# A change to a kernel

A Trainium2 kernel in Tile. Each change is traced through the code before it is run; then its result is given, and at the end why.

## The inputs

From the reference program:

~~~python
D_MODEL = 1024
BATCH = 1
SEQ = 512
DEPTH = 1
MEM_LEN = 256
D_MIX = D_MODEL
D_DIFF = D_MIX // 2
D_HGRN = D_MIX // 4
D_XMEM = D_MIX // 4
H_DIFF = 4
DH_DIFF = D_DIFF // (2 * H_DIFF)
H_HGRN = 4
DK_HGRN = D_HGRN // H_HGRN
H_XMEM = 4
DH_XMEM = D_XMEM // H_XMEM
D_IN_PROJ = 3 * D_DIFF + 5 * D_HGRN + D_XMEM
Q_BLOCK = 128
HGRN_CHUNK = 16
N_EXPERTS = 32
TOP_K = 4
D_EXPERT = D_MODEL
SWIGLU_ALPHA = 1.702
SWIGLU_LIMIT = 7.0
MOE_BLOCK = 256
NORM_EPS = 1e-5
kernel_name = "hybrid_diffattn_hgrn2_memxattn_moe_encoder"
_first_inputs = setup_inputs
_narrow_inputs = setup_inputs
~~~

The reference program's inputs, by name, type and shape:

~~~text
x: float32 [1, 512, 1024]
mem: float32 [1, 256, 1024]
w_in: float32 [1, 1024, 3072]
lam_q1: float32 [1, 64]
lam_k1: float32 [1, 64]
lam_q2: float32 [1, 64]
lam_k2: float32 [1, 64]
diff_norm_w: float32 [1, 128]
hgrn_lb_fwd: float32 [2, 256]
hgrn_lb_bwd: float32 [2, 256]
hgrn_norm_w: float32 [1, 256]
w_mem_kv: float32 [1, 1024, 512]
w_o: float32 [1, 1024, 1024]
ln1_g: float32 [1, 1024]
ln1_b: float32 [1, 1024]
router_w: float32 [1, 1024, 32]
router_b: float32 [1, 32]
w_gate_up: float32 [1, 32, 1024, 2048]
b_gate_up: float32 [1, 32, 2048]
w_down: float32 [1, 32, 1024, 1024]
b_down: float32 [1, 32, 1024]
ln2_g: float32 [1, 1024]
ln2_b: float32 [1, 1024]
~~~

## The kernel

This version passes the check below. Parts that the changes do not touch are left out, as marked.

~~~python
import math
from contextlib import ExitStack
import concourse.bass as bass
import concourse.tile as tile
from concourse import mybir
from concourse.bass import ds
from concourse._compat import with_exitstack
F32 = mybir.dt.float32
F32R = mybir.dt.float32r
BF16 = mybir.dt.bfloat16
I32 = mybir.dt.int32
U32 = mybir.dt.uint32
AF = mybir.ActivationFunctionType
OP = mybir.AluOpType
AX = mybir.AxisListType
PSUM = bass.MemoryType.PSUM
DRAM = bass.MemoryType.DRAM
T, D, P = 512, 1024, 128
NT, KD = T // P, D // P
E, TOPK = 32, 4
BIG = 8192
# ... lines 22 to 27 stand in the diff
EPS = 1e-5
@with_exitstack
def tile_encoder_layer(ctx: ExitStack, tc: tile.TileContext, a, out, dbg=None, stage=9):
    nc = tc.nc
    dbg = dbg or {}
    def dump(name, ap):
        if name in dbg:
            nc.sync.dma_start(dbg[name], ap)
    def raw_ap(t, off, dims):
        return bass.AP(tensor=t.tensor, offset=t.offset + off, ap=dims)
    def rsqrt_newton(y, v, tmp, scale=1.0, one=True):
        nc.vector.tensor_scalar(tmp, v, scale, EPS, op0=OP.mult, op1=OP.add)
        nc.vector.tensor_scalar(v, v, -0.5 * scale, -0.5 * EPS, op0=OP.mult, op1=OP.add)
        nc.vector.tensor_scalar(tmp.bitcast(I32), tmp.bitcast(I32), 1, None, op0=OP.logical_shift_right)
        nc.vector.tensor_scalar(y.bitcast(I32), tmp.bitcast(I32), -1.0, float(0x5f3759df), op0=OP.mult, op1=OP.add)
        for _ in range(3):
            if one:
                nc.vector.scalar_tensor_tensor(tmp, y, y, v, op0=OP.mult, op1=OP.mult)
            else:
                nc.vector.tensor_mul(tmp, y, y)
                nc.vector.tensor_mul(tmp, tmp, v)
            nc.vector.scalar_tensor_tensor(y, tmp, 1.5, y, op0=OP.add, op1=OP.mult)
    def layer_norm(row, w, gb):
        nc.vector.bn_aggr(w[:, 12:14], w[:, 0:12].rearrange("p (c s) -> p c s", s=6))
        rsqrt_newton(w[:, 15:16], w[:, 13:14], w[:, 16:17])
        nc.vector.scalar_tensor_tensor(row, row, w[:, 12:13], gb[:, 0, :], op0=OP.subtract, op1=OP.mult)
        nc.vector.scalar_tensor_tensor(row, row, w[:, 15:16], gb[:, 1, :], op0=OP.mult, op1=OP.add)
    cst = ctx.enter_context(tc.tile_pool(name="cst", bufs=1))
    dram = ctx.enter_context(tc.tile_pool(name="dram", bufs=1, space=DRAM))
    right, late, mid, left = ExitStack(), ExitStack(), ExitStack(), ExitStack()
    ab = right.enter_context(tc.tile_pool(name="ab", bufs=1, side="right"))
# ... lines 59 to 62 left out
    ps = psx.enter_context(tc.tile_pool(name="ps", bufs=1, space=PSUM))
    def s8(name, shape, dt=F32):
        return ab.tile(shape, dt, name=name, tag="s8", bufs=6)
    def x8(name, shape, dt=F32):
        return lx.tile(shape, dt, name=name, tag="x8", bufs=3)
    def s4(name, shape, dt=F32):
        return ab.tile(shape, dt, name=name, tag="s4", bufs=7)
    def x4(name, shape, dt=F32):
        return lx.tile(shape, dt, name=name, tag="x4", bufs=2)
    def t2(name):
        return ab.tile([P, T], F32, name=name, tag="t2", bufs=5)
    def bank(shape, name="gen"):
        return ps.tile(shape, F32, name=name, tag="gen", bufs=gen)
    M = 256
    ms = s8("ms", [P, KD, M])
    def chunk(c, pool=None, bufs=3, first=False):
        res = []
        pool = pool or pa
        for u in range(2):
            if first:
                nc.sync.dma_start(ms[:, 4 * u:4 * u + 4, :], a["memT"][4 * u:4 * u + 4].rearrange("k p t -> p k t"))
            r = (s4("raw", [P, 4, 256]) if c == 13 else
                 pool.tile([P, 4, 256], F32, name="raw", tag="raw", bufs=3 if bufs == 3 else 1))
            nc.sync.dma_start(r, a["wp"][c][:, 1024 * u:1024 * u + 1024].rearrange("p (k n) -> p k n", k=4))
            res.append([r, pool, bufs])
# ... lines 88 to 91 left out
    def split(w, us=(0, 1)):
        for i in us:
            r, pool, bufs = w[i]
            wh = pool.tile([P, 4, 256], F32R, name="wh", tag="wh", bufs=bufs)
            wl = pool.tile([P, 4, 256], F32R, name="wl", tag="wl", bufs=bufs)
            split_into(wh, wl, r)
            w[i] = (wh, wl)
        return w
    def split_into(wh, wl, r):
        nc.scalar.activation(wh, r, AF.Copy)
        nc.vector.tensor_sub(wl, r, wh.bitcast(F32))
    y_dram = dram.tile([T * TOPK, D], F32, name="y_dram")
    def clear():
        zero = s4("zero", [P, D])
        nc.gpsimd.memset(zero, 0.0)
        for i in range(T * TOPK // P):
            nc.sync.dma_start(raw_ap(y_dram, i * P * D, [[D, P], [1, D]]), zero)
            yield
    clears = clear()
    w12 = chunk(12, first=True)
    w13 = chunk(13)
    xr = []
    for i in range(2):
        xr.append(s8("xr", [P, 4, T]))
        nc.sync.dma_start(xr[i], a["xT"][4 * i:4 * i + 4].rearrange("k p t -> p k t"))
# ... lines 117 to 119 left out
    ident = cst.tile([P, P], F32, name="ident")
    nc.vector.tensor_scalar(ident, pj, 0.0, None, op0=OP.is_equal)
    before = lx.tile([P, P], BF16, name="before")
    nc.vector.tensor_scalar(before, pj, 0.0, None, op0=OP.is_gt)
    rws = lx.tile([P, KD, 2, E], F32, name="rws")
    nc.gpsimd.dma_start(rws[:, :, 1, :], raw_ap(a["router_w"], 0, [[E, P], [P * E, KD], [1, E]]))
    rbias = lx.tile([P, E], F32, name="rbias")
    nc.gpsimd.dma_start(rbias, raw_ap(a["router_b"], 0, [[0, P], [1, E]]))
    lnT = lx.tile([P, 2, KD], F32, name="lnT")
    nc.gpsimd.dma_start(lnT, a["ln1T"])
    one1 = ab.tile([P, P], F32, name="one1")
    nc.vector.memset(one1, 1.0)
    lamv = t2("lamv")[:, 0:256].rearrange("p (a b) -> p a b", a=4)
    for i, n in enumerate(("lam_q1", "lam_k1", "lam_q2", "lam_k2")):
        nc.gpsimd.dma_start(lamv[:, i, :], raw_ap(a[n], 0, [[0, P], [1, 64]]))
    lbr = ab.tile([P, 2, 4], F32, name="lbr")
    for i, n in enumerate(("hgrn_lb_fwd", "hgrn_lb_bwd")):
        for r in range(2):
            nc.gpsimd.dma_start(lbr[64 * i:64 * i + 64, r, :], raw_ap(a[n], 256 * r, [[1, 64], [64, 4]]))
    nw = ab.tile([P, 3], F32, name="nw")
    nc.gpsimd.dma_start(nw[:, 0:1], raw_ap(a["diff_norm_w"], 0, [[1, P], [1, 1]]))
    nc.gpsimd.dma_start(nw[:, 1:3], raw_ap(a["hgrn_norm_w"], 0, [[1, P], [P, 2]]))
    xh = px.tile([P, KD, T], F32R, name="xh", tag="xh", bufs=1)
    xl = px.tile([P, KD, T], F32R, name="xl", tag="xl", bufs=1)
    def split_x(ks):
        for k in ks:
            src = xr[k // 4][:, k % 4, :]
            nc.scalar.activation(xh[:, k, :], src, AF.Copy)
            nc.vector.tensor_sub(xl[:, k, :], src, xh[:, k, :].bitcast(F32))
    def three(p, xh, xl, wh, wl, first, last=False):
        nc.tensor.matmul(p, xh, wh, start=first, stop=False)
        nc.tensor.matmul(p, xl, wh, start=False, stop=False)
        nc.tensor.matmul(p, xh, wl, start=False, stop=last)
    def chan(w, j, xh=xh, xl=xl, n=T):
        p = ps.tile([P, T], F32, name="mm", tag="mm", bufs=MM)
        s = slice(j * P, (j + 1) * P)
        for k in range(KD):
# ... lines 157 to 160 left out
            nc.tensor.matmul(p[:, :n], wl[:, c, s], xh[:, k, :], start=False, stop=(k == KD - 1))
        return p
    def tok(w, tt, xh=xh, xl=xl, p=None):
        p = ps.tile([P, 2, 256], F32, name="mm", tag="mm", bufs=MM) if p is None else p
        for i in range(2):
            s = slice((tt + i) * P, (tt + i + 1) * P)
            for k in range(KD):
# ... lines 168 to 171 left out
                nc.tensor.matmul(p[:, i, :], xh[:, k, s], wl[:, c, :], start=False, stop=(k == KD - 1))
        return p
    s12 = lx.tile([P, 2, E], F32, name="s12")
    def router_sums():
        for c in range(2):
            nc.vector.tensor_mul(rws[:, :, c, :], rws[:, :, 1, :], lnT[:, c, :].unsqueeze(2).to_broadcast([P, KD, E]))
        p = bank([P, 2 * E])
        for k in range(KD):
            nc.tensor.matmul(p, one1, rws[:, k].rearrange("p c e -> p (c e)"), start=(k == 0), stop=(k == KD - 1))
# ... lines 181 to 184 left out
    mh, ml = s8("mh", [P, KD, M], F32R), s8("ml", [P, KD, M], F32R)
    with tc.manual_schedule(engines={e.engine for e in (nc.tensor, nc.vector, nc.scalar)}):
        pk = [ps.tile([P, T], F32, name="mm", tag="mm", bufs=MM) for j in range(2)]
        for u in range(2):
            k4 = slice(4 * u, 4 * u + 4)
            split_into(mh[:, k4, :], ml[:, k4, :], ms[:, k4, :])
            wh, wl = split(w12, (u,))[u]
            for j in range(2):
                s = slice(j * P, (j + 1) * P)
# ... lines 194 to 198 left out
        for j in range(2):
            nc.scalar.activation(mkT[:, j, :], pk[j][:, 0:M], AF.Copy)
# ... lines 201 to 233 left out
    def proj_tok(c, dst, d0=0, fn=AF.Copy):
        w = split(chunk(c))
        for tt in (0, 2):
# ... lines 237 to 312 left out
    def levels():
# ... lines 314 to 318 left out
        for l in range(6):
            m = 1 << l
            Kz = s8("Kz", [P, 4, T])
            for i in range(2):
                nc.scalar.activation(halves(Kz, m)[:, :, i, :], halves(K, m)[:, :, i, :], AF.Copy,
                                     scale=kmask[:, i:i + 1])
# ... lines 325 to 337 left out
    def hgrn_head(h):
# ... lines 339 to 362 left out
        for i in range(2):
            base = own[:, 0:T]
            dst = bass.AP(tensor=base.tensor, offset=base.offset + i * T + (1 - i) * P,
# ... lines 366 to 379 left out
        for tt in range(NT):
# ... lines 381 to 397 left out
    def diff_scores(h, qt):
# ... lines 399 to 403 left out
        for m in range(2):
# ... lines 405 to 409 left out
            nc.vector.tensor_tensor_reduce(out=e, in0=p, in1=bias[0][:, o:o + T], op0=OP.add, op1=OP.max,
                                           scale=1.0, scalar=-3.0e38, accum_out=st[:, m:m + 1])
# ... lines 412 to 504 left out
    for i in range(n + lag + 2):
# ... lines 506 to 511 left out
        if 0 <= i - 2 < n:
            h, qt = units[i - 2]
            diff_transpose(h, qt, es.pop(i - 2))
            if qt == NT - 1:
                diff_values(h)
                rms(catd[:, :, h, :], 128, slice(4 * h, 4 * h + 4))
# ... lines 518 to 529 left out
    ps = psx.enter_context(tc.tile_pool(name="ps2", bufs=1, space=PSUM, reuse_waits="tile"))
    pb1 = mid.enter_context(tc.tile_pool(name="pb1", bufs=1, reuse_waits="tile"))
    wos = [split(chunk(14 + c, pb1, 4)) for c in range(2)]
    cTh = px.tile([P, KD, T], F32R, name="cTh", tag="xh", bufs=1)
    cTl = px.tile([P, KD, T], F32R, name="cTl", tag="xl", bufs=1)
    def cat_t(k):
        p = bank([P, NT, P])
        for tt in range(NT):
            src = (catd[:, tt, k, :] if k < 4 else catg[:, tt, (k - 4) * P:(k - 3) * P] if k < 6 else
                   catm[:, tt, 2 * (k - 6):2 * (k - 6) + 2, :].rearrange("p h d -> p (h d)"))
            nc.tensor.transpose(p[:, tt, :], src, ident)
        pf = p.rearrange("p a b -> p (a b)")
        sc = dnw if k < 4 else nw[:, 1 + k - 4:2 + k - 4] if k < 6 else 1.0
        nc.scalar.activation(cTh[:, k, :], pf, AF.Copy, scale=sc)
        nc.vector.scalar_tensor_tensor(cTl[:, k, :], pf, sc, cTh[:, k, :].bitcast(F32), op0=OP.mult, op1=OP.subtract)
# ... lines 545 to 547 left out
    gb = x8("gb", [P, 2, D])
    nc.scalar.dma_start(gb[:, 0, :], raw_ap(a["ln1_g"], 0, [[0, P], [1, D]]))
    nc.scalar.dma_start(gb[:, 1, :], raw_ap(a["ln1_b"], 0, [[0, P], [1, D]]))
    hs = []
    for i in range(2):
        hs.append(x8("hs", [P, 2, D]))
        nc.scalar.dma_start(hs[i], raw_ap(a["x"], 2 * i * P * D, [[D, P], [P * D, 2], [1, D]]))
    lnt = cst.tile([P, NT, 20], F32, name="lnt")
    h_dram = dram.tile([T, D], F32, name="h_dram")
# ... lines 557 to 573 left out
    wrow = cst.tile([P, KD], F32, name="wrow")
    nc.gpsimd.iota(wrow, pattern=[[P, KD]], base=0, channel_multiplier=1, allow_small_or_imprecise_dtypes=True)
    wrow2 = cst.tile([P, KD], F32, name="wrow2")
    nc.gpsimd.tensor_scalar(wrow2, wrow, 2.0, None, op0=OP.mult)
    cur = cst.tile([P, 1], F32, name="cur")
    nc.vector.memset(cur, 0.0)
    posm = cst.tile([P, NT, E], F32, name="posm")
    R = cst.tile([P, NT, E, 3], F32, name="R")
    sel = cst.tile([P, NT, E], BF16, name="sel")
    hT, rt_w = {}, {}
    def transposed(tt, u):
        if u == 0:
            hT[tt] = x4("hT", [P, KD, P])
        p = bank([P, 4, P])
        for k in range(4):
            nc.tensor.transpose(p[:, k, :], hs[tt // 2][:, tt % 2, (4 * u + k) * P:(4 * u + k + 1) * P], ident)
        nc.scalar.activation(hT[tt][:, 4 * u:4 * u + 4, :], p, AF.Copy)
    def statistics(tt):
        w = lnt[:, tt, :]
        nc.vector.bn_aggr(w[:, 12:14], w[:, 0:12].rearrange("p (c s) -> p c s", s=6))
        rsqrt_newton(w[:, 15:16], w[:, 13:14], w[:, 16:17])
        nc.vector.tensor_scalar(w[:, 18:19], w[:, 12:13], -1.0, None, op0=OP.mult)
        nc.vector.tensor_mul(w[:, 17:18], w[:, 18:19], w[:, 15:16])
    def normed(tt):
        ht, w = hs[tt // 2][:, tt % 2, :], lnt[:, tt, :]
        nc.scalar.activation(ht[:, 512:D], ht[:, 512:D], AF.Identity, bias=w[:, 17:18], scale=w[:, 15:16])
        nc.gpsimd.tensor_mul(ht[:, 512:D], ht[:, 512:D], gb[:, 0, 512:D])
        nc.gpsimd.tensor_add(ht[:, 512:D], ht[:, 512:D], gb[:, 1, 512:D])
        nc.vector.scalar_tensor_tensor(ht[:, 0:512], ht[:, 0:512], w[:, 12:13], gb[:, 0, 0:512],
                                       op0=OP.subtract, op1=OP.mult)
        nc.vector.scalar_tensor_tensor(ht[:, 0:512], ht[:, 0:512], w[:, 15:16], gb[:, 1, 0:512],
                                       op0=OP.mult, op1=OP.add)
        nc.gpsimd.dma_start(h_dram[tt * P:(tt + 1) * P, :], ht)
    b3 = [P, TOPK, E]
    def over_k(dst, t):
        nc.vector.tensor_reduce(dst, t.rearrange("p k e -> p e k"), axis=AX.X, op=OP.add)
    def best_four(tt):
        p = bank([P, E])
        for k in range(KD):
            nc.tensor.matmul(p, hT[tt][:, k, :], rws[:, k, 0, :], start=(k == 0), stop=(k == KD - 1))
# ... lines 614 to 616 left out
        nc.vector.scalar_tensor_tensor(lg, s12[:, 0, :], lnt[:, tt, 18:19], p, op0=OP.mult, op1=OP.add)
        nc.vector.scalar_tensor_tensor(lg, lg, lnt[:, tt, 15:16], s12[:, 1, :], op0=OP.mult, op1=OP.add)
# ... lines 619 to 621 left out
        nc.vector.tensor_scalar(sm[:, 0:1], best[:, 0:1], -1.0, None, op0=OP.mult)
# ... lines 623 to 630 left out
    def positions(tt):
# ... lines 632 to 636 left out
        nc.vector.scalar_tensor_tensor(posm[:, tt, :], p, 1.0, dense, op0=OP.add, op1=OP.mult)
        nc.vector.tensor_scalar(posm[:, tt, :], posm[:, tt, :], -1.0, None, op0=OP.add)
    def gates(tt):
        eq, _, g4, sm = rt_w[tt]
        nc.vector.reciprocal(sm[:, 1:2], sm[:, 1:2])
        nc.vector.tensor_scalar(g4, g4, sm[:, 1:2], None, op0=OP.mult)
        nc.vector.tensor_mul(eq[:, 1], eq[:, 0], g4.unsqueeze(2).to_broadcast(b3))
        over_k(R[:, tt, :, 2], eq[:, 1])
        nc.vector.tensor_mul(eq[:, 1], eq[:, 0], ik.unsqueeze(2).to_broadcast(b3))
        over_k(R[:, tt, :, 1], eq[:, 1])
        nc.vector.tensor_scalar(R[:, tt, :, 1], R[:, tt, :, 1], itok[:, 1, tt:tt + 1], None, op0=OP.add)
        nc.vector.tensor_copy(R[:, tt, :, 0], itok[:, 0, tt:tt + 1].to_broadcast([P, E]))
    def counts():
        p = bank([P, E])
        for tt in range(NT):
# ... lines 652 to 668 left out
    def places(tt):
        if tt == 0:
            x0.extend(ps.tile([P, 4, P], F32, name="x0", tag="x0", bufs=2) for i in range(2))
        o = o0[tt] = lx.tile([P, P], F32, name="o0", tag="o0", bufs=2)
        nc.vector.tensor_tensor(o, islot, posm[:, tt, 0:1].to_broadcast([P, P]), op=OP.is_equal)
    def rows_of_first(tt, u):
        o = o0[tt]
        for k in range(4 * u, 4 * u + 4):
            nc.tensor.matmul(x0[k // 4][:, k % 4, :], hs[tt // 2][:, tt % 2, k * P:(k + 1) * P], o,
                             start=(tt == 0 and k % 4 == 0), stop=(tt == NT - 1 and k % 4 == 3))
    right.close()
    MR, MO = 7, 4
    F = D
    WGU = a["w_gate_up"].rearrange("l e d f -> (l e d) f")
    mb = ctx.enter_context(tc.tile_pool(name="mb", bufs=1, side="right", reuse_waits="tile"))
    mr = ctx.enter_context(tc.tile_pool(name="mr", bufs=1, side="right", reuse_waits="tile"))
    pb2 = mid.enter_context(tc.tile_pool(name="pb2", bufs=1, side="right", reuse_waits="tile"))
# ... lines 686 to 692 stand in the diff
        if isinstance(r, tuple):
            for c in range(2):
                nc.sync.dma_start(r[c], src[:, c, :])
        else:
            nc.sync.dma_start(r.rearrange("p (c f) -> p c f", c=2), src)
        return r
    for c in (16, 17):
        r = raw_mr()
        nc.sync.dma_start(r, a["wp"][c])
        wos.append([[r[:, 1024 * u:1024 * u + 1024].rearrange("p (k n) -> p k n", k=4), pb2, 4] for u in range(2)])
    braw = raw_mr()
    BB = ((0, 2 * F, a["b_gate_up"]), (64, F, a["b_down"]))
    for r, n, src in BB:
        for i in range(2):
            nc.scalar.dma_start(braw[r + 32 * i:r + 32 * i + 32, 0:n], raw_ap(src, 0, [[n, E], [1, n]]))
    early = {("gu", 0, k): load("gu", 0, k, raw_mr()) for k in range(4)}
    for c in (("gu", 0, 4), ("gu", 1, 0)):
        early[c] = load(*c, raw_mr())
    bb = mb.tile([P, 2 * F], F32R, name="bb")
    def biases():
        for r, n, _ in BB:
            nc.scalar.activation(bb[r:r + 64, 0:n], braw[r:r + 64, 0:n], AF.Copy)
            lo = slice(r + 32, r + 64)
            nc.gpsimd.tensor_sub(bb[lo, 0:n], braw[lo, 0:n], bb[lo, 0:n].bitcast(F32))
        early["gu", 1, 1] = load("gu", 1, 1, raw_mr())
    ps_o = {}
    def w_o(tt, c2):
        p = ps_o[tt, c2] = ps.tile([P, 2, 256], F32, name="mm", tag="mm", bufs=MM)
        for i in range(2):
            for j, k in enumerate(korder):
                wh, wl = wos[2 * c2 + i][k // 4]
                c = k % 4
                s = slice(tt * P, (tt + 1) * P)
                nc.tensor.matmul(p[:, i, :], cTh[:, k, s], wh[:, c, :], start=(j == 0), stop=False)
                nc.tensor.matmul(p[:, i, :], cTl[:, k, s], wh[:, c, :], start=False, stop=False)
                nc.tensor.matmul(p[:, i, :], cTh[:, k, s], wl[:, c, :], start=False, stop=(j == KD - 1))
    def resid(tt, c2):
        p, ht = ps_o.pop((tt, c2)), hs[tt // 2][:, tt % 2, :]
        s = slice(c2 * 512, c2 * 512 + 512)
        nc.vector.scalar_tensor_tensor(ht[:, s], ht[:, s], ALPHA, p.rearrange("p a b -> p (a b)"),
                                       op0=OP.mult, op1=OP.add)
        nc.vector.bn_stats(lnt[:, tt, 6 * c2:6 * c2 + 6], ht[:, s])
# ... lines 735 to 784 left out
    mo = ctx.enter_context(tc.tile_pool(name="mo", bufs=1, side="right", reuse_waits="tile"))
    def whigh(r):
        wh, wl = (mo.tile([P, 2 * F], F32R, name="w" + n, tag="w" + n, bufs=3) for n in "hl")
        r = [(t, wh[:, F * i:F * i + t.shape[1]], wl[:, F * i:F * i + t.shape[1]])
             for i, t in enumerate(r if isinstance(r, tuple) else (r,))]
        for t, h, _ in r:
            nc.scalar.activation(h, t, AF.Copy)
# ... lines 792 to 796 left out
    def wsplit(r):
        return wlow(whigh(r))
    xg2 = [mo.tile([P, D], F32, name="xg%d" % i) for i in range(2)]
    for t in xg2:
        nc.gpsimd.memset(t, 0.0)
    def raw_mo(i):
        last = i >= MO - 2
        return mo.tile([P, 2 * F], F32, name="wr", tag="wr%d" % last, bufs=2 if last else MO - 2)
    for k in range(MO):
        if k == MO - 2:
            early["gu", 0, 0] = [wsplit(early["gu", 0, 0])]
        early["gu", 1, k + 2] = load("gu", 1, k + 2, raw_mo(k))
# ... lines 809 to 815 left out
    split1 = {1: whigh(early["gu", 0, 1])}
    best_four(3)
    normed(3)
    split1[2] = whigh(early["gu", 0, 2])
# ... lines 820 to 831 left out
    late.close()
    mz = ctx.enter_context(tc.tile_pool(name="mz", bufs=1, reuse_waits="tile"))
    WGU2 = a["w_gate_up"].rearrange("l e d (c f) -> (l e d c) f", c=2)
    WDN = a["w_down"].rearrange("l e f d -> (l e f) d")
    hi, lo = (mz.tile([P, KD, P], F32R, name="xT0" + n, tag="xT0" + n, bufs=1) for n in "hl")
    for u in range(2):
        s = slice(4 * u, 4 * u + 4)
        nc.scalar.activation(hi[:, s, :], x0[u], AF.Copy)
        nc.vector.tensor_sub(lo[:, s, :], x0[u], hi[:, s, :].bitcast(F32))
    xT = {0: (hi, lo)}
    order.__exit__(None, None, None)
# ... lines 843 to 854 stand in the diff
            nc.tensor.matmul(p[:, 0:3], oh[:, tt, :], rcols(tt), start=(tt == 0), stop=(tt == NT - 1))
        r = mz.tile([P, 2], F32, name="slot", tag="slot" + z, bufs=6)
        it, iy = (mz.tile([P, 1], I32, name="slot" + n, tag="slot" + n + z, bufs=6) for n in "ty")
        itf, g = r[:, 0:1], r[:, 1:2]
        nc.vector.tensor_scalar(itf, p[:, 0:1], float(BIG), None, op0=OP.add)
        nc.vector.tensor_copy(it, itf)
        nc.vector.tensor_scalar(iy, p[:, 1:2], float(BIG), None, op0=OP.add)
        nc.vector.tensor_copy(g, p[:, 2:3])
        return it, iy, g, itf
    def tpair(name):
        return tuple(mz.tile([P, KD, P], F32R, name=name + n, tag=name + n, bufs=1) for n in "hl")
    def thalf(src, dst, u):
        (hi, lo), s = dst, slice(4 * u, 4 * u + 4)
        p = mp.tile([P, 4, P], F32, name="pt", tag="pt", bufs=2)
        for k in range(4):
            nc.tensor.transpose(p[:, k, :], src[:, (4 * u + k) * P:(4 * u + k + 1) * P], ident)
        nc.scalar.activation(hi[:, s, :], p, AF.Copy)
        nc.vector.tensor_sub(lo[:, s, :], p, hi[:, s, :].bitcast(F32))
    def tsplit(src, name):
        dst = tpair(name)
        for u in range(2):
            thalf(src, dst, u)
        return dst
    def gather(it, i):
        xg = xg2[i % 2]
        nc.gpsimd.indirect_dma_start(out=xg, out_offset=None, in_=h_dram[:, :],
                                     in_offset=bass.IndirectOffsetOnAxis(ap=it[:, :1], axis=0),
                                     bounds_check=T - 1, oob_is_err=False)
# ... lines 883 to 905 stand in the diff
        return mp.tile([P, 2, 512], F32, name="yy", tag="yy", bufs=1)
    def gate(p):
        pv = p.rearrange("p b (f u) -> p (b f) u", u=2)
        glu = mz.tile([P, F], F32, name="glu", tag="glu", bufs=1)
        nc.vector.tensor_scalar(glu, pv[:, :, 0], 7.0, None, op0=OP.min)
        return glu
    def sigmoid(glu):
        sg = mz.tile([P, F], F32, name="sg", tag="sg", bufs=1)
        nc.scalar.activation(sg, glu, AF.Sigmoid, scale=1.702)
        return sg
    def linear(p):
        pv = p.rearrange("p b (f u) -> p (b f) u", u=2)
        lin = mz.tile([P, F], F32, name="lin", tag="lin", bufs=1)
        nc.vector.tensor_scalar(lin, pv[:, :, 1], 7.0, -7.0, op0=OP.min, op1=OP.max)
        return lin
    def act(glu, sg, lin, eng):
        eng.tensor_mul(glu, glu, sg)
        nc.vector.scalar_tensor_tensor(glu, lin, 1.0, glu, op0=OP.add, op1=OP.mult)
        return glu
    def flat(p):
        return p.rearrange("p a b -> p (a b)")
    def banks(p):
        return [p[:, b, :] for b in range(p.shape[1])]
    def store(p, iy, g):
        y = mz.tile([P, D], F32, name="y", tag="y", bufs=2)
        nc.scalar.activation(y, p, AF.Copy, scale=g)
        scatter(y, iy)
    def keep(p, g, tags, bufs):
        h, l = (mz.tile([P, D], F32R, name=t, tag=t, bufs=bufs) for t in tags)
        s = [slice(512 * b, 512 * b + 512) for b in range(2)]
        for b in range(2):
            nc.scalar.activation(h[:, s[b]], p[b], AF.Copy, scale=g)
        for b in range(2):
            nc.vector.scalar_tensor_tensor(l[:, s[b]], p[b], g, h[:, s[b]].bitcast(F32), op0=OP.mult, op1=OP.subtract)
# ... lines 940 to 943 left out
    def onehot(match):
        o = mz.tile([P, P], F32R, name="oneh", tag="oneh", bufs=3)
        nc.vector.tensor_tensor(o, erow.to_broadcast([P, P]), match.to_broadcast([P, P]), op=OP.is_equal)
        return o
    def expert_slots(e, oh):
        return slots(oh, lambda tt: R[:, tt, e, :])
    def mz2(*tags):
        return tuple(mz.tile([P, F], F32, name=t, tag=t, bufs=n) for t, n in tags)
    tc.no_sync_barrier()
    n = nc.values_load(ntrip, min_val=0, max_val=15)
    with tc.For_i(0, n, 1):
# ... lines 955 to 957 left out
        tmp = mz.tile([P, F], F32, name="lin", tag="lin", bufs=1)[:, 0:NT * 3 * E]
        tmp = tmp.rearrange("p (t c e) -> p t c e", t=NT, c=3)
        widx = cst.tile([P, 3, KD], I32, name="widx")
        nc.vector.tensor_scalar(s1, cend, cur, None, op0=OP.is_gt)
        nc.vector.scalar_tensor_tensor(s1, cum, cur, s1, op0=OP.is_le, op1=OP.mult)
# ... lines 963 to 967 left out
        nc.vector.tensor_scalar(ei[:, 1:2], ei[:, 1:2], 128.0, 128.0, op0=OP.mult, op1=OP.add)
        nc.vector.tensor_scalar(ei[:, 2:3], ei[:, 0:1], float(D), None, op0=OP.mult)
        nc.vector.tensor_scalar(widx[:, 2, :], wrow, ei[:, 2:3], None, op0=OP.add)
        for c in range(2):
            nc.vector.tensor_scalar(ei[:, 3:4], ei[:, 2:3], 2.0, float(c), op0=OP.mult, op1=OP.add)
# ... lines 973 to 976 left out
        nc.vector.tensor_mul(tmp[:, :, 0, :], posm, sb)
        nc.vector.tensor_reduce(pe, tmp[:, :, 0, :], axis=AX.X, op=OP.add)
        nc.vector.tensor_scalar(pe, pe, ei[:, 1:2], None, op0=OP.subtract)
        nc.vector.tensor_mul(tmp.rearrange("p t c e -> p t e c"), R,
                             s1.unsqueeze(1).unsqueeze(3).to_broadcast([P, NT, E, 3]))
        nc.vector.tensor_reduce(Re, tmp, axis=AX.X, op=OP.add)
        def rows(w, c, k):
            wi = mz.tile([P, 1], I32, name="wi", tag="wi", bufs=2)
            nc.vector.tensor_copy(wi, widx[:, c, k:k + 1])
            wl = mz.tile([P, D], F32R, name="y", tag="y", bufs=2)
            wh = mz.tile([P, D], F32R, name="y", tag="y", bufs=2)
            r = mz.tile([P, D], F32, name="sg", tag="sg", bufs=1)
            nc.gpsimd.indirect_dma_start(out=r, out_offset=None, in_=w,
                                         in_offset=bass.IndirectOffsetOnAxis(ap=wi[:, :1], axis=0),
                                         bounds_check=w.shape[0] - 1, oob_is_err=False)
            nc.scalar.activation(wh, r, AF.Copy)
            nc.vector.tensor_sub(wl, r, wh.bitcast(F32))
            return wh, wl
        it, iy, g, _ = slots(slot_map(pe), lambda tt: Re[:, tt, :])
        xr = tsplit(gather(it, 0), "xT1")
        oneh = onehot(ei[:, 0:1])
        p = hh()
# ... lines 999 to 1011 stand in the diff
    early[("gu", 0, 7)] = load("gu", 0, 7, mz2(("glu", 1), ("lin", 1)))
    early[("gu", 1, 2 + MO)] = load("gu", 1, 2 + MO, mz2(("y", 2), ("y", 2)))
    seq = [(kind, e - d, k) for e in range(E + 1) for kind, d, n in (("gu", 0, KD), ("dn", 1, 4))
           for k in range(n) if 0 <= e - d < E]
    sub = {}
    for k in split1:
        sub["gu", 0, k] = wlow(split1[k])
        del early["gu", 0, k]
# ... lines 1020 to 1025 stand in the diff
            early[c] = load(*c, raw())
    def ahead():
# ... lines 1028 to 1036 stand in the diff
    def prepare(e, part):
# ... lines 1038 to 1048 stand in the diff
                store(flat(py[e]), sl[e][1], sl[e][2])
            else:
                yl.append(keep(banks(py[e]), sl[e][2], ("lin", "sg"), 1))
        if part == 1:
# ... lines 1053 to 1067 stand in the diff
        if k in (0, 1, 5, 6):
            c, b = k // 5, k % 5
            r, s = 32 * c, slice(512 * b, 512 * b + 512)
# ... lines 1071 to 1077 stand in the diff
    order = tc.manual_schedule(engines={nc.sync.engine, *busy})
    order.__enter__()
    for e in range(E):
        ph[e] = hh()
        for k in range(KD):
            if e or k:
                ahead()
            gu_rows(ph[e], xT[e], k, 0, sub.pop(("gu", e, k)))
# ... lines 1086 to 1101 stand in the diff
                for c, n in enumerate(("ln2_g", "ln2_b")):
                    nc.sync.dma_start(xg2[0][32 * c:32 * c + 1, :], raw_ap(a[n], 0, [[D, 1], [1, D]]))
            if e == E - 2 and k == 7:
# ... lines 1105 to 1115 stand in the diff
            py[e - 1] = yy()
        for k in range(4):
            z = e == E - 1
            if k == 0:
                glu[e] = gate(ph[e])
            if k == 1:
                lin[e] = linear(ph[e])
            if e > 0:
                ahead()
            if k == 0:
                sg[e] = sigmoid(glu[e])
            if k == 1:
# ... lines 1128 to 1154 stand in the diff
    def add_sums(tt):
# ... lines 1156 to 1162 stand in the diff
        nc.vector.bn_aggr(w[:, 12:14], w[:, 0:12].rearrange("p (c s) -> p c s", s=6))
        rsqrt_newton(w[:, 15:16], w[:, 13:14], w[:, 16:17])
        if tt == NT - 1:
            return
        nc.vector.scalar_tensor_tensor(w[:, 17:18], w[:, 12:13], -1.0, w[:, 15:16], op0=OP.mult, op1=OP.mult)
        for c in range(2):
            s = slice(512 * c, 512 * c + 512)
            nc.scalar.activation(hrs[tt][:, s], hrs[tt][:, s] if tt < 2 else sums[tt][c], AF.Identity,
                                 bias=w[:, 17:18], scale=w[:, 15:16])
    def finished(tt, engs):
        row = hrs[tt]
        for c in range(2):
            s = slice(512 * c, 512 * c + 512)
            if tt == NT - 1:
                nc.vector.scalar_tensor_tensor(row[:, s], sums[tt][c], lnt[:, tt, 12:13], gb2[0][:, s],
                                               op0=OP.subtract, op1=OP.mult)
                nc.vector.scalar_tensor_tensor(row[:, s], row[:, s], lnt[:, tt, 15:16], gb2[1][:, s],
                                               op0=OP.mult, op1=OP.add)
            else:
# ... lines 1182 to 1231 stand in the diff
        add_pe(2, i)
    stats(2)
    nc.gpsimd.tensor_add(ys[3][2], ys[3][2], ys[3][3])
    for i in range(3):
        add_pe(3, i)
    finished(1, (nc.vector, nc.gpsimd))
    norm(2)
    finished(2, (nc.gpsimd, nc.gpsimd))
    stats(3)
    norm(3)
    finished(3, None)
    order.__exit__(None, None, None)
def layouts(i):
    import numpy as np
    a = {n: np.ascontiguousarray(i[n]) for n in _INS}
    w = a.pop("w_in")[0]
    dq, dk, dv, hq, ff, fb, hi, hg, mq = np.split(w, np.cumsum([512, 512, 512, 256, 256, 256, 256, 256]), axis=1)
    fs = np.stack([ff.reshape(D, 4, 64), fb.reshape(D, 4, 64)], axis=2).reshape(D, 512)
    cols = np.concatenate([hq, fs, hg, hi, dq, dk, dv, mq, a.pop("w_mem_kv")[0], a.pop("w_o")[0]], axis=1)
    n = cols.shape[1] // 256
    a["wp"] = np.ascontiguousarray(cols.reshape(KD, P, n, 256).transpose(2, 1, 0, 3).reshape(n, P, KD * 256))
    a["xT"] = np.ascontiguousarray(a["x"][0].T.reshape(KD, P, T))
    a["ln1T"] = np.ascontiguousarray(np.stack([a[n].reshape(KD, P).T for n in ("ln1_g", "ln1_b")], axis=1))
    a["memT"] = np.ascontiguousarray(a.pop("mem")[0].T.reshape(KD, P, -1))
    return a
_INS = ['x', 'mem', 'w_in', 'lam_q1', 'lam_k1', 'lam_q2', 'lam_k2', 'diff_norm_w', 'hgrn_lb_fwd', 'hgrn_lb_bwd',
        'hgrn_norm_w', 'w_mem_kv', 'w_o', 'ln1_g', 'ln1_b', 'router_w', 'router_b', 'w_gate_up', 'b_gate_up',
        'w_down', 'b_down', 'ln2_g', 'ln2_b']
def kernel(**inputs):
# ... lines 1261 to 1265 left out
    for name, v in layouts({n: _np.asarray(inputs[n]) for n in _INS}).items():
        arrays[f"in_{name}_dram"] = v
        aps[name] = nc.dram_tensor(f"in_{name}_dram", v.shape, mybir.dt.from_np(v.dtype), kind="ExternalInput").ap()
    out = nc.dram_tensor("out_0_dram", (1, T, D), F32, kind="ExternalOutput").ap()
# ... lines 1270 to 1273 left out
~~~

## The check

Each version is built for the chip and then run in the instruction-level simulator with its race detector on. The run must end, and the outputs must be finite and agree with the reference within bounds. A version can fail by a data race, a semaphore race, a deadlock, NaN or inf, wrong values, a read of memory that it has not written, or a refusal by the build. The simulator fills memory that was never written with NaN and refuses most reads of bytes that still belong to an earlier tile. Tile gives a tile its slot at its first write; tiles of one tag take their slots in the order in which the code first writes them, while other ready work may be reordered; a deadlock over slots is found when the kernel is built.

## Change 1, to the kernel above

~~~diff
--- before.py
+++ after.py
@@ -22,6 +22,7 @@
 MM, GEN = 2, 6
 MULS = "pp"
 FT = 2
+PAIRS = (7, 11, 13, 15, 19, 21, 23, 27, 29)
 KPE, PL = (0, 0, 0, 1), (1, 1, 1, 1)
 LAM_INIT = 0.8 - 0.6 * math.exp(-0.3 * 0)
 ALPHA = 2.0 ** 0.25
@@ -686,7 +687,9 @@
     def raw_mr():
         return mr.tile([P, 2 * F], F32, name="wr", tag="wr", bufs=MR)
     def load(kind, e, k, r):
-        if kind == "gu":
+        if kind == "h":
+            src = raw_ap(h_dram, 2 * k * P * D, [[D, P], [P * D, 2], [1, D]])
+        elif kind == "gu":
             src = WGU[e * D + k * P:e * D + (k + 1) * P, :].rearrange("p (c f) -> p c f", c=2)
         else:
             src = raw_ap(a["w_down"], (e * F + 2 * k * P) * D, [[D, P], [P * D, 2], [1, D]])
@@ -843,12 +846,15 @@
     tc.no_sync_barrier()
     psx.close()
     mp = ctx.enter_context(tc.tile_pool(name="mp", bufs=1, space=PSUM))
-    def slot_map(pos):
-        oh = mz.tile([P, NT, P], F32, name="oh", tag="oh", bufs=2)
+    pairs = []
+    def slot_map(pos, u=0):
+        if u == 0:
+            pairs.append(mz.tile([P, NT, 2, P], F32R, name="oh", tag="oh", bufs=1))
+        oh = pairs[-1][:, :, u, :]
         b3 = [P, NT, P]
         nc.vector.tensor_tensor(oh, islot.unsqueeze(1).to_broadcast(b3), pos.unsqueeze(2).to_broadcast(b3),
                                 op=OP.is_equal)
-        return oh
+        return oh.bitcast(F32)
     def slots(oh, rcols, z=""):
         p = mp.tile([P, 512], F32, name="pt", tag="pt", bufs=2)
         for tt in range(NT):
@@ -883,23 +889,23 @@
         return xg
     nraw = [0]
     def raw():
-        i = nraw[0] % (MR + MO)
+        i = nraw[0]
         nraw[0] += 1
-        return raw_mo(i - MR) if i >= MR else raw_mr()
+        return raw_mr() if i >= LAP * (MR + MO) or i % (MR + MO) < MR else raw_mo(i % (MR + MO) - MR)
     def products(sums, w):
         for i, n in ((0, 2), (1, 1)):
-            for p, s, x, first in sums:
+            for p, s, x, first, last in sums:
                 for j in range(n):
-                    nc.tensor.matmul(p, x[j], w[i][:, s], start=(first and i + j == 0), stop=False)
+                    nc.tensor.matmul(p, x[j], w[i][:, s], start=(first and i + j == 0), stop=(last and i == 1))
     def gu_rows(p, xT, k, b0, w):
-        products([(p[:, b0 + i, :], slice(512 * i, 512 * i + 512), [t[:, k, :] for t in xT], k == 0)
+        products([(p[:, b0 + i, :], slice(512 * i, 512 * i + 512), [t[:, k, :] for t in xT], k == 0, False)
                   for i in range(w[0].shape[1] // 512)], w)
     def dn_rows(p, aT, f0, w):
         products([(p[b], slice(u * D + 512 * b, u * D + 512 * b + 512), [t[:, f0 + u, :] for t in aT],
-                   f0 + u == 0) for u in range(w[0].shape[1] // D) for b in range(2)], w)
-    def add_bias(p, oneh, r):
+                   f0 + u == 0, f0 + u == KD - 1) for u in range(w[0].shape[1] // D) for b in range(2)], w)
+    def add_bias(p, oneh):
         for b in range(len(p)):
-            nc.tensor.matmul(p[b], oneh[r, :], bb[r, 512 * b:512 * b + 512], start=False, stop=True)
+            nc.tensor.matmul(p[b], oneh[0:64, :], bb[0:64, 512 * b:512 * b + 512], start=False, stop=True)
     def hh():
         return mp.tile([P, 4, 512], F32, name="hh", tag="hh", bufs=1)
     def yy():
@@ -999,13 +1005,12 @@
         for k in range(KD):
             for c in range(2):
                 gu_rows(p, xr, k, 2 * c, rows(WGU2, c, k))
-        add_bias(banks(p), oneh, slice(0, 64))
+        add_bias(banks(p), oneh)
         glu = gate(p)
         aT = tsplit(act(glu, sigmoid(glu), linear(p), nc.vector), "aT")
         p = yy()
         for k in range(KD):
             dn_rows(banks(p), aT, k, rows(WDN, 2, k))
-        add_bias(banks(p), oneh, slice(64, P))
         store(flat(p), iy, g)
     early[("gu", 0, 5)] = load("gu", 0, 5, mz2(("xT1h", 1), ("xT1l", 1)))
     early[("gu", 0, 6)] = load("gu", 0, 6, mz2(("aTh", 1), ("aTl", 1)))
@@ -1020,6 +1025,12 @@
     sub["gu", 0, 0] = early.pop(("gu", 0, 0))[0]
     todo = [c for c in seq if c not in sub]
     rest = [c for c in todo if c not in early]
+    LAP = 4
+    i = todo.index(rest[LAP * (MR + MO)])
+    todo[i:i] = [("h", 0, 0), ("h", 0, 1)]
+    rest = [c for c in todo if c not in early]
+    hrow = {}
+    by_pe = {e for a in PAIRS for e in (a, a + 1)}
     def refill():
         if rest:
             c = rest.pop(0)
@@ -1028,9 +1039,14 @@
         if todo:
             c = todo.pop(0)
             r = early.pop(c)
-            sub[c] = wsplit(r)
+            if c[0] == "h":
+                split_rows(c[2], r)
+            else:
+                sub[c] = wsplit(r)
             if not isinstance(r, tuple):
                 refill()
+            if c[0] == "h":
+                ahead()
     sl, oneh, yl = {}, {}, []
     ohs = {}
     py, ph, glu, sg, lin, aT = {}, {}, {}, {}, {}, {}
@@ -1038,11 +1054,33 @@
         if e >= E:
             return
         if part == 0:
-            ohs[e] = slot_map(posm[:, :, e])
+            ohs[e] = slot_map(posm[:, :, e], (e + 1) % 2 if pairs else 0)
         else:
             sl[e] = expert_slots(e, ohs.pop(e))
-            if e:
+            if e and e not in by_pe:
                 xg[e] = gather(sl[e][0], e)
+    def pick_rows(e, u):
+        if u == 0:
+            for i in (e, e + 1):
+                xT[i] = tpair("xT%d" % (i % 2))
+        for j in range(2):
+            p = mp.tile([P, 512], F32, name="pt", tag="pt", bufs=2)
+            pv = p.rearrange("p (k i s) -> p k i s", k=2, i=2)
+            for k in range(2):
+                c = slice((2 * u + k) * P, (2 * u + k + 1) * P)
+                for tt in range(NT):
+                    nc.tensor.matmul(pv[:, k], hrow[tt][j][:, c], pairs[-1][:, tt], start=(tt == 0), stop=(tt == NT - 1))
+            for i in range(2):
+                dst = xT[e + i][j][:, 2 * u:2 * u + 2, :]
+                if j == 0:
+                    nc.scalar.activation(dst, pv[:, :, i, :], AF.Copy)
+                else:
+                    nc.vector.tensor_copy(dst, pv[:, :, i, :])
+    def split_rows(i, r):
+        t = [mo.tile([P, 2 * F], F32R, name="wr", tag="wr%d" % j, bufs=2) for j in range(2)]
+        split_into(*t, r)
+        for u in range(2):
+            hrow[2 * i + u] = [v[:, u * D:(u + 1) * D] for v in t]
     def finish(e, part):
         if part == 0 and e >= 0:
             if e < E - 2:
@@ -1053,15 +1091,23 @@
             aT[e + 1] = tpair("aT" if e + 1 < E - 1 else "xT0")
         if part > 0:
             thalf(glu[e + 1], aT[e + 1], part - 1)
-    def slab():
-        return raw().rearrange("p (c d) -> p c d", c=2)
     def last_rows(k):
         if k in (4, 5):
             i = k - 4
-            ohl.append(mz.tile([P, NT, P], F32R, name="ohl", tag="oh", bufs=2))
+            if i == 0:
+                t = mz.tile([P, NT, 2, P], F32R, name="oh", tag="oh", bufs=1)
+                ohl.extend([t[:, :, 0, :], t[:, :, 1, :]])
             for tt in range(NT):
                 nc.vector.tensor_scalar(ohl[i][:, tt, :], islot, float(P * tt), sl[E - 2 + i][3],
                                         op0=OP.add, op1=OP.is_equal)
+        if k == 8:
+            gt.extend(mz.tile([P, 2, NT, P], F32R, name="glu", tag="glu", bufs=1)[64:P, j] for j in range(2))
+            p = mp.tile([P, NT, P], F32, name="pt", tag="pt", bufs=2)
+            for tt in range(NT):
+                for r in (64, 96):
+                    nc.tensor.transpose(p[r:r + 32, tt, :], R[:, tt, :, 2], ident)
+            nc.scalar.activation(gt[0], p[64:P], AF.Copy)
+            nc.vector.tensor_sub(gt[1][0:32], p[64:96], gt[0][0:32].bitcast(F32))
         if k < 0:
             one1.append(mz.tile([P, P], F32R, name="oneh", tag="oneh", bufs=3))
             nc.vector.memset(one1[0].bitcast(F32), 1.0)
@@ -1071,7 +1117,7 @@
             p = mp.tile([P, 512], F32, name="pt", tag="pt", bufs=2)
             nc.tensor.matmul(p, one1[0].bitcast(F32)[r:r + 1, :], xg2[0][r:r + 1, s], start=True, stop=True)
             nc.scalar.activation(gb2[c][:, s], p, AF.Copy)
-    ohl, one1, gb2 = [], [], xg2[::-1]
+    ohl, one1, gt, gb2 = [], [], [], xg2[::-1]
     xg = {}
     for _ in range(len(sub)):
         refill()
@@ -1086,16 +1132,16 @@
             if e == 0:
                 if k in (0, 1):
                     prepare(1, k)
-                if k in (4, 5):
-                    prepare(0, k - 4)
+                if k in (2, 3):
+                    prepare(0, k - 2)
+                if k in (5, 6):
+                    prepare(2, k - 5)
             elif k == 0:
                 finish(e - 2, 0)
             elif k in (FT, FT + 1):
                 finish(e - 2, k - FT + 1)
-            if k in (2, 4) and (e > 0 or k == 2):
+            if k in (2, 4) and e > 0:
                 prepare(e + 2, k // 2 - 1)
-            if e == 0 and k == 6:
-                prepare(2, 1)
             if k == 3:
                 oneh[e] = onehot(ie[:, e:e + 1])
             if e == E - 2 and k == 0:
@@ -1105,11 +1151,11 @@
                 last_rows(-1)
             if e == E - 1:
                 last_rows(k)
-            if k in (6, 7) and e + 1 < E and e > 0:
+            if k in (6, 7) and e + 1 < E and e > 0 and e + 1 not in by_pe:
                 if k == 6:
                     xT[e + 1] = tpair("xT%d" % ((e + 1) % 2))
                 thalf(xg[e + 1], xT[e + 1], k - 6)
-        add_bias(banks(ph[e]), oneh[e], slice(0, 64))
+        add_bias(banks(ph[e]), oneh[e])
         if e == 0:
             xT[1] = tsplit(xg[1], "xT1")
         if e > 0:
@@ -1128,27 +1174,29 @@
                 act(glu[e], sg[e], lin[e], nc.gpsimd)
             if e > 0:
                 dn_rows(banks(py[e - 1]), aT[e - 1], 2 * k, sub.pop(("dn", e - 1, k)))
+            if e + 1 in PAIRS:
+                pick_rows(e + 1, k)
             if k == 2 and z:
                 finish(e - 1, 1)
                 finish(e - 1, 2)
-        if e > 0:
-            add_bias(banks(py[e - 1]), oneh[e - 1], slice(64, P))
+                last_rows(8)
     def place(tt, i):
         for b in range(2):
+            s = slice(512 * b, 512 * b + 512)
+            if i == 0:
+                for j, n in ((0, 64), (1, 32)):
+                    nc.tensor.matmul(sums[tt][b], gt[j][0:n, tt, :], bb[64:64 + n, s], start=False, stop=False)
             for j in range(2):
-                nc.tensor.matmul(sums[tt][b], ohl[i][:, tt, :], yl[i][j][:, 512 * b:512 * b + 512],
-                                 start=(i + j == 0), stop=(tt not in last and i + j == 2))
+                nc.tensor.matmul(sums[tt][b], ohl[i][:, tt, :], yl[i][j][:, s], start=False, stop=(tt not in last and i + j == 2))
     def add_pe(tt, k):
         for b in range(2):
             nc.tensor.matmul(sums[tt][b], ident, ys[tt][k][:, 512 * b:512 * b + 512],
                              start=False, stop=(k == last[tt]))
-    def add(tt, y):
-        row = hrs[tt]
-        nc.vector.scalar_tensor_tensor(row, row, scales[tt], y, op0=OP.mult, op1=OP.add)
-        scales[tt] = 1.0
     def add_h(tt):
         for b in range(2):
-            nc.tensor.matmul(sums[tt][b], aident, hrs[tt][:, 512 * b:512 * b + 512], start=False, stop=False)
+            for i, j in ((0, 0), (0, 1), (1, 0)):
+                nc.tensor.matmul(sums[tt][b], aident[i], hrow[tt][j][:, 512 * b:512 * b + 512],
+                                 start=(i + j == 0), stop=False)
     def stats(tt):
         for c in range(2):
             nc.vector.bn_stats(lnt[:, tt, 6 * c:6 * c + 6], sums[tt][c])
@@ -1156,7 +1204,7 @@
         w, row = lnt[:, tt, :], hrs[tt]
         for c in range(2):
             s = slice(512 * c, 512 * c + 512)
-            nc.vector.scalar_tensor_tensor(row[:, s], row[:, s], scales[tt], sums[tt][c], op0=OP.mult, op1=OP.add)
+            nc.vector.tensor_add(row[:, s], row[:, s], sums[tt][c])
             nc.vector.bn_stats(w[:, 6 * c:6 * c + 6], row[:, s])
     def norm(tt):
         w = lnt[:, tt, :]
@@ -1182,50 +1230,46 @@
                 engs[0].tensor_mul(row[:, s], row[:, s], gb2[0][:, s])
                 engs[1].tensor_add(row[:, s], row[:, s], gb2[1][:, s])
             (nc.scalar if tt == NT - 1 else nc.sync).dma_start(out[0, tt * P:(tt + 1) * P, s], row[:, s])
-    hrs, ys, sums, scales, last = {}, {}, {}, [ALPHA] * NT, {2: 3, 3: 2}
+    hrs, ys, sums, last = {}, {}, {}, {2: 3, 3: 2}
+    aident = [mz.tile([P, P], F32R, name="oneh", tag="oneh", bufs=3) for i in range(2)]
+    nc.scalar.activation(aident[0], ident, AF.Copy, scale=ALPHA)
+    nc.vector.scalar_tensor_tensor(aident[1], ident, ALPHA, aident[0].bitcast(F32), op0=OP.mult, op1=OP.subtract)
     py[E - 1] = [mp.tile([P, 512], F32, name="pt", tag="pt", bufs=2) for b in range(2)]
     for k in range(4):
         ahead()
         if k == 1:
             for tt in range(NT):
-                if tt % 2 == 0:
-                    r = slab()
-                    nc.sync.dma_start(r, raw_ap(h_dram, tt * P * D, [[D, P], [P * D, 2], [1, D]]))
-                    hrs[tt], hrs[tt + 1] = r[:, 0, :], r[:, 1, :]
                 ys[tt] = []
                 for i in range(2):
-                    yr = slab()
+                    yr = (raw_mr() if 2 * tt + i < MR else raw_mo(MO - 2)).rearrange("p (c d) -> p c d", c=2)
                     nc.sync.dma_start(yr, raw_ap(y_dram, (TOPK * tt * P + 2 * i) * D,
                                                  [[TOPK * D, P], [D, 2], [1, D]]))
                     ys[tt] += [yr[:, 0, :], yr[:, 1, :]]
+                hrs[tt] = ys[tt][0]
         dn_rows(py[E - 1], aT[E - 1], 2 * k, sub.pop(("dn", E - 1, k)))
-    add_bias(py[E - 1], oneh[E - 1], slice(64, P))
     finish(E - 2, 0)
-    aident = mz.tile([P, P], F32R, name="oneh", tag="oneh", bufs=3).bitcast(F32)
-    nc.vector.tensor_scalar(aident, ident, ALPHA, None, op0=OP.mult)
     p = hh()
     sums = {0: banks(p)[:2], 1: banks(p)[2:], 2: banks(yy())}
     for tt in range(3):
+        add_h(tt)
         place(tt, 0)
     yl.append(keep(py[E - 1], sl[E - 1][2], ("y", "y"), 2))
-    add(0, ys[0][0])
-    add(0, ys[0][1])
+    nc.vector.tensor_add(ys[0][0], ys[0][0], ys[0][1])
     nc.gpsimd.tensor_add(ys[0][2], ys[0][2], ys[0][3])
     place(0, 1)
     place(1, 1)
     nc.gpsimd.tensor_add(ys[1][2], ys[1][2], ys[1][3])
-    add(0, ys[0][2])
+    nc.vector.tensor_add(ys[0][0], ys[0][0], ys[0][2])
     add_sums(0)
     place(2, 1)
     sums[3] = [mp.tile([P, 512], F32, name="pt", tag="pt", bufs=2) for b in range(2)]
+    add_h(3)
     place(3, 0)
     place(3, 1)
-    add_h(2)
-    add_h(3)
     norm(0)
     finished(0, (nc.gpsimd, nc.gpsimd))
-    for i in range(3):
-        add(1, ys[1][i])
+    for i in range(1, 3):
+        nc.vector.tensor_add(ys[1][0], ys[1][0], ys[1][i])
     add_sums(1)
     norm(1)
     for i in range(4):
~~~

### Trace

1. The diff, hunk by hunk.
   - `PAIRS` is a new tuple of nine odd experts.
   - `load` gains kind "h", reading h_dram rows.
   - `slot_map`: tag "oh" becomes one [P, NT, 2, P] F32R tile, bufs 1, shared by two experts.
   - `raw` stops cycling into mo after 4 laps of 11.
   - `products` takes a `last` flag, and `add_bias` uses only bb rows 0:64.
   - The For_i body drops its down-bias add.
   - `todo` gains ("h",0,0) and ("h",0,1); `ahead` routes them to `split_rows`.
   - `prepare`: gathers are skipped for `by_pe` experts. `pick_rows` does them by matmul with pairs[-1].
   - `last_rows`: ohl shares one "oh" tile; k == 8 builds gt in tag "glu".
   - The main loop moves its prepare calls.
   - The tail: `place` adds the bias through gt and bb[64:], `add_h` uses hrow, and hrs aliases ys[tt][0].

2. SBUF space. The old "oh" took 2 × NT·P·4 = 2 × 2048 B; the new one takes 1 × 4096 B. Tag "glu" held [P, F] F32 = 4096 B; gt's tile is 2·4·128·4 = 4096 B. The tags "wr0" and "wr1" in mo keep two bufs of 8192 B (MO - 2 = 2). "oneh" keeps 3. No growth appears.

3. `raw` and the `rest` order. With LAP = 4, `rest[44]` is the first load not taken from laps 0..3, and both h entries enter `todo` before it. `rest` is rebuilt, so h0 is rest[44] and h1 is rest[45]. The count nraw = 44 gives raw_mr, as does every later one. Do the initial loads sit outside `nraw`? They call raw_mr and raw_mo directly: mr gets gu00, 01, 02, 03, 04, gu10, gu11, and wos and braw before them; mo gets gu12 to gu15. The wrap is consistent with refill after each release.

4. Are the mo slots free when `split_rows` allocates wr0 × 2 and wr1 × 2? Call 0 takes one wr0 and one wr1; call 1 takes the others. `nraw` 40..43 (40 % 11 = 7..10) were the last mo tiles, loaded for rest[40..43], which precede h0 in `todo` and are consumed by `wsplit` before it. Wr tiles alternate i = 0, 1 in wr0 and 2, 3 in wr1. By h0's `ahead`, rest[43] has been split, so all four are released. The reads are whigh's activation and wlow, both issued earlier. No cycle.

5. Later use of wr1: the tail calls `raw_mo(MO - 2)` for ys, tag "wr1", whose two slots hold the wl halves of hrow. The tail index 2·tt + i runs 0..7 with MR = 7, so only the eighth (tt = 3, i = 1) takes a wr1 slot. That tile follows two wr1 tiles, so it needs the oldest, split_rows(0)'s t[1], which is hrow[0][1] and hrow[1][1]. These are read in the tail by `add_h(0)` and `add_h(1)`, after the load at k == 1. Question: is this a slot deadlock, or does program order allow it? The tile is first written by `nc.sync.dma_start(yr, ...)` at k == 1 of the last loop. It must wait for the release of the older tile, whose release depends on all accessors, add_h(0) and add_h(1) among them. Sync is in the manual order (`engines={nc.sync.engine, *busy}`), so the DMA waits in its queue while PE goes on.

6. Does PE reach add_h(0) and add_h(1) without needing a later sync instruction? In the tail after k == 1 the remaining `dn_rows` need `sub` entries already loaded. The ys DMA for tt = 3, i = 1 is the last sync load of the loop; later sync instructions are out stores. After the loop, add_h(0) reads aident and hrow and writes `sums[0]`, from hh. hh is freed by gate and linear of E - 1; yy by the keep of E - 2 in `finish(E - 2, 0)`. None needs ys[3]. So the DMA's wait ends after add_h(1), and ys[3][2] is read only later, by `nc.gpsimd.tensor_add(ys[3][2], ys[3][2], ys[3][3])`. Under manual order a wait for a later PE instruction from another engine is acyclic as long as neither it nor what is ahead of it on PE needs the waiting instruction. Whether the builder's slot allocation accepts a writer that precedes in program order the last readers of the old tile is the open matter: Tile releases a tile after its accessors, and a tile first written in code order before those accessors are traced has its slot request ahead of them.

7. That pattern compared with printed passing code: `mp.tile` "pt" and others are requested only after their predecessor's last access in code. `mz.tile` "y" pairs in `rows` behave the same way. In the old tail `slab()` cycled through raws whose old contents were already consumed. For the new one, the sync DMA precedes add_h(0) in code. Scheduling priority permits PE to advance while sync is blocked, because `manual_schedule` orders each engine's stream alone. The dependency graph is: DMA(ys[3]) ← release ← add_h(0), add_h(1) ← keep(E - 2), linear(E - 1). No edge returns to the DMA, so the graph is acyclic.

8. The other seven ys use raw_mr: seven mr slots, with prior mr tiles holding the last weights. At k == 1, ahead has been called twice in the tail. The remaining ("dn", E-1, 2..3) raws sit in mr until ahead at k = 2, 3, so up to two ys loads wait for those. Sync's ys DMAs block, and ahead's wsplit runs on Scalar and Vector with raws already loaded. No cycle.

9. PAIRS and pairs. Main prepare(1, k) uses u = (1+1) % 2 = 0 only if `pairs` is nonempty; For_i's slot_map(pe) already appended. Expert 1: u = 0, new tile. Expert 0 at k = 2, 3: u = 1, same tile. Expert 2 at k = 5, 6: u = 1, overwriting. Expert 3 (prepare at e = 1): u = 0, new tile; expert 4 at e = 2: u = 1. For pair (7, 8): 7 is prepared at e = 5 and 8 at e = 6, k 2 and 4. `pick_rows(7, k)` runs at e = 6 in the down phase, after prepare(8). prepare(9) at e = 7 makes a new tile after it. So pairs[-1] holds 7 and 8.

10. pick_rows and xT: e = 6 allocates xT[7] and xT[8], tags xT1 and xT0. xT0's old tile, xT[6], was last read in gu_rows of e = 6, already issued. xT1's xT[5] is done. For e + 1 = 8, `thalf` is skipped. xT[9], gathered, is built at e = 8, k 6 and 7. Gather 9 goes to xg2[1].

11. hrow must exist by e = 6. rest[44] counts from the front: preloaded are gu0 0–7 and gu1 0–6 (0..5 and 2 + MO = 6). So rest starts at gu1,7, then dn0 (4), then 12 per expert: index 0 is gu1,7; 1–4 dn0; 5–12 gu2, 13–16 dn1; 17–28 gu3, dn2; 29–40 gu4, dn3; 41–48 gu5. So h lands before gu(5,3), consumed in e = 4 or 5. hrow precedes e = 6.

12. pick_rows' matmul: p viewed "(k i s)" as 2·2·128 = 512, one bank. `pv[:, k]` is 256 columns; start at each k clears the bank's bits. k = 0's group is closed before k = 1 starts and data are kept. hrow and pairs are both F32R; the one-hot is written through F32R. The `oh` for F32 slots is bitcast. The sum hi + lo selects exactly, and padded slots give zeros.

13. gt: tag "glu" [P, 2, NT, P] sliced `[64:P, j]`. gt[0] has 64 rows, gt[1] reads rows 0:32, that is partitions 64..95. The transposes write p[64:96] and p[96:128] with input R[:, tt, :, 2], 32 columns; R is stepped by 3 elements. bb rows 64–95 hold b_down high, 96–127 low. Then gt hi × (bhi + blo) plus gt lo × bhi is right. Partitions start at 64, aligned with bb[64:64 + n]. Is "glu" free? `last_rows(8)` follows finish(E-1, 2), whose thalf reads glu[E - 1]; it closes. The transposes into rows 96: output column tile 96 with 32 columns, legal per the Trainium skill's matching rule. R's gates cover every top-k expert, including overflow ones served by For_i, so dropping the bias there agrees.

14. `stop` moves: dn_rows at f0 + u == 7 now stops, also j loops with i == 1 last. Sums open at add_h with start; place has start=False. `stop=(tt not in last and i + j == 2)` closes. In hh, sums[0] and [1] occupy separate banks. Store for e < E - 2 omits bias; gt supplies it with R gates for all tokens. aident is two oneh tiles, bufs 3, with oneh[E-1] last read by add_bias earlier; one1 has been read at k = 6 of E - 1.

15. Weighing. hrow's ALPHA product drops lo × lo only. The riskiest new access is the eighth ys load over split_rows' wr1 slot while add_h(0) still reads it; the release dependency and the acyclic order of step 7 close it. The low tile of step 13 is bounded by its written rows. A deadlock at build remains the main residual risk. Forecast: it passes.

Verdict before the run: it passes the check (chance of passing: 62 in 100).

### Result

The version deadlocked.

~~~text
DeadlockException: Deadlock detected!
Tile glu_13687 (needed by I-13698, InstTensorTensor from kernel.py::1110) is waiting for a slot of tag 'glu' (without tag= or offset=, a tile's tag is its name) of pool 'mz' (bufs=1); all of that tag's slots are held by glu_13686.
Tile pt_13720 (needed by I-13727, InstMatmult from kernel.py::899) is waiting for a slot of tag 'pt' (without tag= or offset=, a tile's tag is its name) of pool 'mp' (bufs=2); all of that tag's slots are held by pt_13688, pt_13719.
Tile wh_13737 (needed by I-13739, InstActivation from kernel.py::794) is waiting for a slot of tag 'wh' (without tag= or offset=, a tile's tag is its name) of pool 'mo' (bufs=3); all of that tag's slots are held by wh_13654, wh_13699, wh_13721.
Tile wr_13749 (needed by I-13750, InstDMACopy from kernel.py::1245) is waiting for a slot of tag 'wr' (without tag= or offset=, a tile's tag is its name) of pool 'mr' (bufs=7); all of that tag's slots are held by wr_13435, wr_13461, wr_13482, wr_13741, wr_13743, wr_13745, wr_13747.
If the tiles on a line above must be live at the same time, raise bufs= for their tag or give some of them another tag.
  line 1314, in kernel: with tile.TileContext(nc) as tc:
~~~

## Trying a fix

The first line of the message is the root. In `last_rows`, `k == 8`, the new `gt.extend(mz.tile(...)[64:P, j] for j in range(2))` evaluates `mz.tile` inside the generator, once for each j, so it makes two "glu" tiles where bufs=1; steps 2 and 13 counted one. The activation into `gt[0]` gives glu_13686 the slot. `tensor_sub` (I-13698) writes `gt[1]`, glu_13687, but also reads `gt[0]`, so it is itself one of the accessors that must end before glu_13686 gives up the slot: a cycle. pt_13688, `p` here, then waits for that subtraction, so pt_13720 of the tail's `py[E - 1]` waits; wh_13737 and the row load wr_13749 likely queue behind it. A repair can supply one tile with two views; it is 4096 B already. The other printed generators that make tiles use distinct tags or enough bufs.

~~~diff
--- before.py
+++ after.py
@@ -1102,5 +1102,6 @@
                                         op0=OP.add, op1=OP.is_equal)
         if k == 8:
-            gt.extend(mz.tile([P, 2, NT, P], F32R, name="glu", tag="glu", bufs=1)[64:P, j] for j in range(2))
+            t = mz.tile([P, 2, NT, P], F32R, name="glu", tag="glu", bufs=1)
+            gt.extend([t[64:P, 0], t[64:P, 1]])
             p = mp.tile([P, NT, P], F32, name="pt", tag="pt", bufs=2)
             for tt in range(NT):
~~~

Both halves of `gt` now lie in one tile of 4096 B, first written after the transposes of `glu[E - 1]`, so the subtraction needs no second slot and the bank of `p` is freed. No space is added. What remains is what the deadlock hid: the eighth row load waits in "wr1" for `add_h(0)` and `add_h(1)`, which need nothing from it, and the values of the new sums are untested. A pass is likelier than not. Chance of passing: 77 in 100.

The patched version was refused by the build.

~~~text
DOES NOT COMPILE: (Matmult: I-13688)Source Kernel "kernel:"File "kernel.py",line 1109 [INTERNAL_ERROR] [NCC_IBIR151] PSUM partition on transpose matrix multiplication outputs must be 0, got partition 64 instead!
[cut]
~~~

### A second try, on top of the first

The run shows the first fault gone: the build reports no slot deadlock now, and a fault that it hid appears. NCC_IBIR151 refuses I-13688 at line 1109, `nc.tensor.transpose(p[r:r + 32, tt, :], R[:, tt, :, 2], ident)` with r = 64: the output of a transpose matmul must start at PSUM partition 0. The next pass, r = 96, would be refused too. Step 13 called these positions legal, but the matching rule for start partitions does not lift this one. The change wants the gates at 64:96 and 96:128, beside the bias rows of `bb`. An ordinary matmul gives the same values: with `R[:, tt, :, 2]` stationary and `ident` moving it computes the transpose, and its output may start at 64 or 96. The other printed transposes all write from partition 0.

~~~diff
--- before.py
+++ after.py
@@ -1107,5 +1107,5 @@
             for tt in range(NT):
                 for r in (64, 96):
-                    nc.tensor.transpose(p[r:r + 32, tt, :], R[:, tt, :, 2], ident)
+                    nc.tensor.matmul(p[r:r + 32, tt, :], R[:, tt, :, 2], ident, start=True, stop=True)
             nc.scalar.activation(gt[0], p[64:P], AF.Copy)
             nc.vector.tensor_sub(gt[1][0:32], p[64:96], gt[0][0:32].bitcast(F32))
~~~

The refused rule names transposes only, so a plain matmul into column tiles 64 and 96 should build. Each is a whole group; its start clears bits, not the data of earlier `tt` in the bank. Both operands are F32 and each product is a gate times one or zero. No space or slot changes. The race and value checks of the tail have still not run, and another hidden fault there is the main risk. Chance of passing: 77 in 100.

The patched version passed the check.

The second run confirms that both patches together pass the check: the slot deadlock and the refused transpose output are gone, and the race and value checks of the tail now hold. The patched version was not run on a chip. It cures both faults. It gives up no part of the change: `gt` keeps its 4096 B and both halves, and the gates still reach partitions 64 to 127. The links marked likely, from the stuck "pt" tile to the weight split and the row load, were not tested alone.

## Why change 1 failed

A tile is released only after all its accessors. So an instruction that first writes one tile of a one-slot tag may not read another of that tag. The message shows that case: I-13698 waits for the slot that glu_13686 holds, and it reads `gt[0]`, which is glu_13686, so it is itself one of the accessors that the release waits for. Before the change the down bias was added through `oneh` and `bb[64:]`, with no `gt`, and each printed use of "glu" made one tile.

The second fault has a rule of its own, given by the build: a transpose matmul must write PSUM from partition 0. An ordinary matmul of F32 operands, as here, may start at a column tile. The Trainium skill's TensorE page gives the output's start partition, at 0, 32, 64 or 96, as the column tile. The same page describes a transpose as a matmul with `transpose_mode` on and the identity as an operand, so the plain product with `ident` gives the same layout. Before the change the printed transposes all wrote from partition 0, so nothing met this rule.

On a chip. The build stops while the instructions are being ordered, so no program exists and nothing reaches a chip.

The trace in hindsight. Steps 2 and 13 went wrong. Step 2 wrote "gt's tile is 2·4·128·4 = 4096 B", correct for one tile, but assumed that the expression makes one. Step 13 asked "Is "glu" free?" and checked only `glu[E - 1]`, never the tile's own twin. In the same hunk, `last_rows` does it safely for "oh": `t` is made once, then sliced twice.

Step 13 also called the transposes into partition 96 "legal per the Trainium skill's matching rule". That rule matches a tile position to the start partitions; the build holds a transpose to its own rule besides. The other printed transposes, all from partition 0, gave no example to lean on. The step also misnamed the call before `last_rows(8)`: with `e` at E - 1, `finish(e - 1, 2)` is `finish(E - 2, 2)`, whose `thalf` reads `glu[E - 1]`.

Step 6 found no returning wait, but did not follow `py[E - 1]` to the "pt" tile that `last_rows(8)` still held. Step 15's forecast of a pass falls with it. Step 8 also misplaced the last weight splits: `sub` starts with at least three entries and `ahead` adds one before every pop but the first, so the last `ahead` that finds work is at `k == 1` at the latest, and no raw waits for `k` = 2 or 3.

Steps 5 to 7 feared the eighth `ys` load on "wr1". The patched version keeps `raw_mo(MO - 2)` and passes, so the acyclic order of step 7 held.

To carry over. When a change slices one buffer into parts inside a comprehension, count how many times the `tile()` call runs and compare that with `bufs`. If all slots of the tag are held by earlier tiles, and each of those has an access that must come after, or is, the first write of the new tile, the build cannot order it. An instruction that first writes one tile of a one-slot tag while it reads another is the shortest case. Check too that a transpose writes PSUM from partition 0; a position that is legal for an ordinary matmul is not thereby legal for a transpose.
